# Retiming of the GLA layer: gate starts, key transposes, mixed value products and sums, and how far output weights are prepared ahead

A Trainium2 kernel in Tile, reviewed for correctness before it was run.

## The reference

~~~python
import jax, jax.numpy as jnp
from jax import lax
import numpy as np
D_MODEL = 1024
BATCH = 1
SEQ = 1024
DEPTH = 2
N_MIXERS = 2
NORM_EPS = 1e-5
DILATED_GROUPS = ((128, 1), (512, 4), (2048, 16))
N_GROUPS = len(DILATED_GROUPS)
ATTN_HEADS = 8
HEAD_DIM = D_MODEL // ATTN_HEADS
ATTN_WIDTH = ATTN_HEADS * HEAD_DIM
ATTN_IN = N_GROUPS * 3 * ATTN_WIDTH
ATTN_BLOCK = 128
ROPE_THETA = 10000.0
GLA_HEADS = 4
GLA_KEY_DIM = D_MODEL // 2
GLA_VAL_DIM = D_MODEL
GLA_DK = GLA_KEY_DIM // GLA_HEADS
GLA_DV = GLA_VAL_DIM // GLA_HEADS
GLA_GATE_RANK = 16
GLA_GATE_NORMALIZER = 16.0
GLA_CHUNK = 64
GLA_IN = 2 * GLA_KEY_DIM + 2 * GLA_VAL_DIM + GLA_GATE_RANK
D_FF = 4 * D_MODEL
kernel_name = "hybrid_dilated_attn_gla_sqrelu"
def rmsnorm(x, w):
    xf = x.astype(jnp.float32)
    y = xf * lax.rsqrt(jnp.mean(xf * xf, axis=-1, keepdims=True) + NORM_EPS)
    return (y * w.astype(jnp.float32)).astype(x.dtype)
def rope_tables(seq_len, dim):
    pos = jnp.arange(seq_len, dtype=jnp.float32)
    inv_freq = ROPE_THETA ** (-jnp.arange(0, dim, 2, dtype=jnp.float32) / dim)
    ang = pos[:, None] * inv_freq[None, :]
    return jnp.cos(ang), jnp.sin(ang)
def apply_rope(t, cos, sin):
    tf = t.astype(jnp.float32)
    half = tf.shape[-1] // 2
    t1, t2 = tf[..., :half], tf[..., half:]
    c = cos[None, :, None, :]
    s = sin[None, :, None, :]
    return jnp.concatenate([t1 * c - t2 * s, t2 * c + t1 * s], axis=-1)
def dilated_group_attention(q, k, v, dil, n_back):
    B, S, H, D = q.shape
    L = S // dil
    def to_res(t):
        return t.reshape(B, L, dil, H, D).transpose(0, 2, 3, 1, 4)
    C = min(ATTN_BLOCK, L)
    nb = -(-L // C)
    Lp = nb * C
    K = n_back + C
    qr = jnp.pad(to_res(q), ((0, 0), (0, 0), (0, 0), (0, Lp - L), (0, 0)))
    qr = qr.reshape(B, dil, H, nb, C, D)
    kv_pad = ((0, 0), (0, 0), (0, 0), (n_back, Lp - L), (0, 0))
    kr = jnp.pad(to_res(k), kv_pad)
    vr = jnp.pad(to_res(v), kv_pad)
    idx = jnp.arange(nb)[:, None] * C + jnp.arange(K)[None, :]
    kb = kr[:, :, :, idx, :]
    vb = vr[:, :, :, idx, :]
    s = jnp.einsum('bzhnqd,bzhnkd->bzhnqk', qr, kb)
    qi = jnp.arange(C)[:, None]
    kj = jnp.arange(K)[None, :]
    rel = qi - kj + n_back
    key_idx = jnp.arange(nb)[:, None, None] * C + kj[None] - n_back
    mask = (rel >= 0) & (rel <= n_back) & (key_idx >= 0)
    s = jnp.where(mask, s, -jnp.inf)
    m = jnp.max(s, axis=-1, keepdims=True)
    p = jnp.exp(s - m)
    l = jnp.sum(p, axis=-1)
    o = jnp.einsum('bzhnqk,bzhnkd->bzhnqd', p, vb) / l[..., None]
    lse = m[..., 0] + jnp.log(l)
    o = o.reshape(B, dil, H, Lp, D)[:, :, :, :L]
    o = o.transpose(0, 3, 1, 2, 4).reshape(B, S, H, D)
    lse = lse.reshape(B, dil, H, Lp)[:, :, :, :L]
    lse = lse.transpose(0, 3, 1, 2).reshape(B, S, H)
    return o, lse
def dilated_attention(h, w_in, w_out):
    B, S, _ = h.shape
    qkv = (h @ w_in).reshape(B, S, N_GROUPS, 3, ATTN_HEADS, HEAD_DIM)
    cos, sin = rope_tables(S, HEAD_DIM)
    outs, lses = [], []
    for g, (window, dil) in enumerate(DILATED_GROUPS):
        q = apply_rope(qkv[:, :, g, 0], cos, sin) * (HEAD_DIM ** -0.5)
        k = apply_rope(qkv[:, :, g, 1], cos, sin)
        v = qkv[:, :, g, 2].astype(jnp.float32)
        o_g, lse_g = dilated_group_attention(q, k, v, dil, window // dil)
        outs.append(o_g)
        lses.append(lse_g)
    alpha = jax.nn.softmax(jnp.stack(lses, axis=0), axis=0)
    o = jnp.sum(alpha[..., None] * jnp.stack(outs, axis=0), axis=0)
    return o.reshape(B, S, ATTN_WIDTH).astype(h.dtype) @ w_out
def gla_mixer(h, w_in, w_gate_up, b_gate, norm_w, w_out):
    B, S, _ = h.shape
    nc = S // GLA_CHUNK
    proj = h @ w_in
    s1 = GLA_KEY_DIM
    s2 = 2 * GLA_KEY_DIM
    s3 = s2 + GLA_VAL_DIM
    s4 = s3 + GLA_VAL_DIM
    q, k, v = proj[..., :s1], proj[..., s1:s2], proj[..., s2:s3]
    g_out, gate_lr = proj[..., s3:s4], proj[..., s4:]
    gk = gate_lr @ w_gate_up + b_gate
    log_a = jax.nn.log_sigmoid(gk.astype(jnp.float32)) / GLA_GATE_NORMALIZER
    def chunked(t, d):
        t = t.astype(jnp.float32).reshape(B, nc, GLA_CHUNK, GLA_HEADS, d)
        return t.transpose(0, 3, 1, 2, 4)
    qc = chunked(q, GLA_DK) * (GLA_DK ** -0.5)
    kc = chunked(k, GLA_DK)
    vc = chunked(v, GLA_DV)
    b = jnp.cumsum(chunked(log_a, GLA_DK), axis=-2)
    b_last = b[..., -1:, :]
    q_t = qc * jnp.exp(b)
    k_t = kc * jnp.exp(-b)
    causal = jnp.tril(jnp.ones((GLA_CHUNK, GLA_CHUNK), dtype=bool))
    A = jnp.where(causal, jnp.einsum('bhncd,bhnsd->bhncs', q_t, k_t), 0.0)
    o_intra = jnp.einsum('bhncs,bhnsv->bhncv', A, vc)
    U = jnp.einsum('bhncd,bhncv->bhndv', kc * jnp.exp(b_last - b), vc)
    decay = jnp.exp(b_last[..., 0, :])
    def step(state, inp):
        u, a = inp
        return a[..., None] * state + u, state
    init = jnp.zeros((B, GLA_HEADS, GLA_DK, GLA_DV), jnp.float32)
    _, s_prev = lax.scan(step, init, (jnp.moveaxis(U, 2, 0), jnp.moveaxis(decay, 2, 0)))
    s_prev = jnp.moveaxis(s_prev, 0, 2)
    o = o_intra + jnp.einsum('bhncd,bhndv->bhncv', q_t, s_prev)
    o = o.transpose(0, 2, 3, 1, 4).reshape(B, S, GLA_HEADS, GLA_DV)
    o = rmsnorm(o, norm_w)
    gate = jax.nn.silu(g_out.astype(jnp.float32)).reshape(B, S, GLA_HEADS, GLA_DV)
    o = (o * gate).reshape(B, S, GLA_VAL_DIM).astype(h.dtype)
    return o @ w_out
def sq_relu_mlp(h, w_up, w_down):
    a = jax.nn.relu(h @ w_up)
    return (a * a) @ w_down
def setup_inputs(seed: int = 0) -> dict:
    key = jax.random.key(seed)
    ks = jax.random.split(key, 16)
    n_attn = (DEPTH + 1) // N_MIXERS
    n_gla = DEPTH // N_MIXERS
    def w(k, shape, fan_in):
        return jax.random.normal(k, shape, jnp.float32) * (fan_in ** -0.5)
    def gain(k, shape):
        return 1.0 + 0.02 * jax.random.normal(k, shape, jnp.float32)
    return {
        "x": jax.random.normal(ks[0], (BATCH, SEQ, D_MODEL), jnp.float32),
        "norm_mix_w": gain(ks[1], (DEPTH, D_MODEL)),
        "norm_mlp_w": gain(ks[2], (DEPTH, D_MODEL)),
        "final_norm_w": gain(ks[3], (D_MODEL,)),
        "attn_w_in": w(ks[4], (n_attn, D_MODEL, ATTN_IN), D_MODEL),
        "attn_w_out": w(ks[5], (n_attn, ATTN_WIDTH, D_MODEL), ATTN_WIDTH),
        "gla_w_in": w(ks[6], (n_gla, D_MODEL, GLA_IN), D_MODEL),
        "gla_w_gate_up": w(ks[7], (n_gla, GLA_GATE_RANK, GLA_KEY_DIM), GLA_GATE_RANK),
        "gla_b_gate": 0.02 * jax.random.normal(ks[8], (n_gla, GLA_KEY_DIM), jnp.float32),
        "gla_norm_w": gain(ks[9], (n_gla, GLA_DV)),
        "gla_w_out": w(ks[10], (n_gla, GLA_VAL_DIM, D_MODEL), GLA_VAL_DIM),
        "mlp_w_up": w(ks[11], (DEPTH, D_MODEL, D_FF), D_MODEL),
        "mlp_w_down": w(ks[12], (DEPTH, D_FF, D_MODEL), D_FF),
    }
def reference(x, norm_mix_w, norm_mlp_w, final_norm_w, attn_w_in, attn_w_out,
              gla_w_in, gla_w_gate_up, gla_b_gate, gla_norm_w, gla_w_out,
              mlp_w_up, mlp_w_down):
    for i in range(DEPTH):
        h = rmsnorm(x, norm_mix_w[i])
        j = i // N_MIXERS
        if i % N_MIXERS == 0:
            x = x + dilated_attention(h, attn_w_in[j], attn_w_out[j])
        else:
            x = x + gla_mixer(h, gla_w_in[j], gla_w_gate_up[j], gla_b_gate[j],
                              gla_norm_w[j], gla_w_out[j])
        h = rmsnorm(x, norm_mlp_w[i])
        x = x + sq_relu_mlp(h, mlp_w_up[i], mlp_w_down[i])
    return rmsnorm(x, final_norm_w)
_drawn_inputs = setup_inputs
def setup_inputs(seed=0):
    import zlib
    import numpy as np
    out = dict(_drawn_inputs(seed))
    spreads = {}
    factors = {'norm_mix_w': 2.924,
     'final_norm_w': 9.054,
     'gla_b_gate': 8.0,
     'gla_norm_w': 20.291,
     'norm_mlp_w': 2.728}
    for name, (base, spread) in spreads.items():
        noise = np.random.default_rng([zlib.crc32(name.encode()), seed]).standard_normal(out[name].shape)
        drawn = base * np.exp(spread * noise) if base else spread * noise
        out[name] = __import__('jax').numpy.asarray(drawn.astype(out[name].dtype))
    for name, factor in factors.items():
        out[name] = (out[name] * factor).astype(out[name].dtype)
    return out
~~~

## The kernel before

This version passed the check below.

Parts that the change does not touch are left out, as marked.

~~~python
import math
from collections import deque
from contextlib import ExitStack
import concourse.bass as bass
import concourse.tile as tile
from concourse import mybir
from concourse._compat import with_exitstack
F32 = mybir.dt.float32
F32R = mybir.dt.float32r
BF16 = mybir.dt.bfloat16
U32 = mybir.dt.uint32
AF = mybir.ActivationFunctionType
OP = mybir.AluOpType
AX = mybir.AxisListType
PSUM = bass.MemoryType.PSUM
DRAM = bass.MemoryType.DRAM
P = 128
D = 1024
S = 1024
NB = S // P
KT = D // P
HEADS = 8
HD = 128
AW = HEADS * HD
NG = 3
FF = 4096
EPS = 1e-5
GH = 4
DK = 128
DV = 256
RANK = 16
CH = 64
GNORM = 16.0
NEG = -1e30
RAW = 4
@with_exitstack
def hybrid_trunk(ctx, tc, x, norm_mix, norm_mlp, norm_fin, a_in, a_out, g_in, g_up, g_b, g_nw,
# ... lines 38 to 40 left out
    cst = ctx.enter_context(tc.tile_pool(name="cst", bufs=1))
    wk = ctx.enter_context(tc.tile_pool(name="wk", bufs=1))
    psp = ctx.enter_context(tc.tile_pool(name="psp", bufs=8, space=PSUM))
    drp = ctx.enter_context(tc.tile_pool(name="drp", bufs=1, space=DRAM))
    ctx.enter_context(tc.manual_schedule())
    def h8(shape, dt, name):
        return wk.tile(shape, dt, name=name, tag="h8", bufs=12)
    def k4(shape, dt, name):
        return wk.tile(shape, dt, name=name, tag="k4", bufs=25)
    def t2(shape, dt, name):
        return wk.tile(shape, dt, name=name, tag="t2", bufs=8)
    def r6(shape, name):
        return wk.tile(shape, F32, name=name, tag="r6", bufs=1)
    def sm(shape, name):
        return wk.tile(shape, F32, name=name, tag="sm", bufs=19)
    def bank(name):
        return psp.tile([P, 512], F32, name=name, tag="ps", bufs=8)
# ... lines 58 to 60 left out
    steps = deque()
    def later(n, fn):
        timed.append((now[0] + n, fn))
    def run_due():
# ... lines 65 to 88 left out
    class Weights:
        def __init__(self):
# ... lines 91 to 95 left out
            self.freed = 0
            self.limit = 5
            self.second = dve
            self.parts = {}
# ... lines 100 to 133 left out
        def pump(self):
            while self.ndma < min(self.nprep + RAW, len(self.slots)):
                self.dma()
            n = min(2, len(self.slots) - self.nprep, self.limit - self.nprep + self.freed)
            if n == 2:
                self.prep(dve)
# ... lines 140 to 149 left out
    W = Weights()
    def cols(w, c0, n, k0=0, nk=KT):
        return w.rearrange("(kt p) c -> p kt c", p=P)[:, k0:k0 + nk, c0:c0 + n]
    def add_two(w, c0, c1):
        W.add(cols(w, c0, 128))
        W.add(cols(w, c1, 128))
    def add_rows(w, k0, by=None):
        for k in range(2):
            W.add(w[P * (k0 + k):P * (k0 + k + 1), :], by and by(k0 + k))
    a_in, a_out, g_in, g_out = a_in[0], a_out[0], g_in[0], g_out[0]
    def plan_gla():
        W.add(cols(g_in, 3072, RANK))
        for h in range(GH):
            add_two(g_in, 512 + DK * h, DK * h)
        for k in range(0, KT, 2):
            add_rows(g_out, k, lambda kt: gnw[:, kt % 2:kt % 2 + 1])
    ident = cst.tile([P, P], F32, name="ident")
    masks = cst.tile([P, 384], F32, name="masks")
# ... lines 168 to 181 left out
    def rstd_of(ss, n, scale):
        v = sm([P, n], "v")
        y = sm([P, n], "y")
        t = sm([P, n], "t")
        dve.tensor_scalar(v, ss, scale, EPS, op0=OP.mult, op1=OP.add)
        act.activation(t, v, AF.Ln)
        act.activation(y, t, AF.Exp, scale=-0.5)
        dve.tensor_tensor(t, y, y, op=OP.mult)
        dve.tensor_tensor(t, t, v, op=OP.mult)
        dve.tensor_scalar(t, t, -0.5, 1.5, op0=OP.mult, op1=OP.add)
        dve.tensor_tensor(y, y, t, op=OP.mult)
        return y
    def row_rstd(rows):
        n = len(rows)
        ss = sm([P, n], "ss")
        for i, r in enumerate(rows):
            junk = t2([P, D], BF16, "junk")
            act.activation(junk, r, AF.Square, accum_out=ss[:, i:i + 1])
        return rstd_of(ss, n, 1.0 / D)
    def norm_scale(rows, wbc, order=(0, 512), step=512, y=None):
        y = row_rstd(rows) if y is None else y
        xn = [k4([P, D], F32, "xn") for _ in rows]
        for c in order:
            sl = slice(c, c + step)
            for i, r in enumerate(rows):
                dve.scalar_tensor_tensor(xn[i][:, sl], r[:, sl], y[:, i:i + 1], wbc[:, sl], op0=OP.mult, op1=OP.mult)
        return xn
    def transpose_pair(src, hi, lo):
        ps = bank("pT").rearrange("p (k t) -> p k t", k=2)
        for k in range(2):
            for i in range(2):
                pe.transpose(ps[:, k, 128 * i:128 * i + 128], src(k, i), ident)
        split(hi, lo, ps)
    def dense_T(w, hT, half, done, more=None):
        ps = bank("pd")
        for kt in range(KT):
            a, b = hT[half][kt // 4].parts(kt % 4)
            mm3(ps, w[0][:, kt, :], w[1][:, kt, :], a, b, kt == 0, kt == KT - 1)
            if kt == 3:
                tick()
            if more and kt == 1 and steps:
                steps.popleft()()
            if more and kt == 5:
                more()
        done(ps)
        tick()
    class Split:
        def __init__(self, hi, lo):
            self.hi, self.lo = hi, lo
        @staticmethod
        def at(tiles, k):
            n = 4 // len(tiles)
            return tiles[k // n][:, k % n, :]
        def parts(self, k):
            return self.at(self.hi, k), self.at(self.lo, k)
    def pieces(c, *sets):
        n = max(len(s) for s in sets)
        sl = slice(256 * c, 256 * c + 256)
        for j in range(n):
            yield tuple(s[j][:, :, sl] if len(s) == n else s[0][:, 2 * j:2 * j + 2, sl] for s in sets)
    class Halves:
        def __init__(self, xs, wbc, up, spill):
            self.xs, self.wbc, self.up, self.spill = xs, wbc, up, spill
            self.xn, self.y = {}, {}
            one = lambda name, dt: [h8([P, 4, 512], dt, name)]
            self.one = one
            self.two = lambda name, dt: [k4([P, 2, 512], dt, name) for _ in range(2)]
            self.a = {}
        def rstd(self, p):
            self.y[p] = row_rstd([self.xs[p][:, 0, :], self.xs[p][:, 1, :]])
        def norm(self, p, order=(0, 512), step=512):
            self.xn[p] = norm_scale([self.xs[p][:, 0, :], self.xs[p][:, 1, :]], self.wbc, order, step,
                                    self.y.pop(p, None))
            if self.spill is not None:
                sp.dma_start(self.spill[256 * p:256 * p + 256, :].rearrange("(i p) d -> p i d", p=P), self.xs[p])
        def turn(self, p, pairs=(0, 2, 1, 3)):
            if p % 2 == 0 and (p // 2, 0) not in self.a:
                for k in range(2):
                    self.a[p // 2, k] = self.one("a", F32)
# ... lines 261 to 269 left out
        def split(self, name, src, c, hi, lo):
            h = self.up.h
            if name not in h:
                h[name] = Split(hi(name + "h", F32R), lo(name + "l", F32R))
            s = h[name]
# ... lines 275 to 281 left out
        def cut(self, name, c):
# ... lines 283 to 286 left out
            small = name in ("s2", "s3", "s4")
            self.split(name, src, c, self.two if small and self.up.small else self.one, self.two if small else self.one)
        def sum3(self):
            a = self.a
# ... lines 291 to 335 left out
        def finish(self):
# ... lines 337 to 342 left out
            self.sum2(0)
            up.done(0, P1)
            up.first_stage(2)
            up.product(0, P2)
# ... lines 347 to 354 left out
            up.product(3, P2)
            up.done(1, P1)
            self.sum1(1)
            self.sum2(1)
            split("s2", self.s2, self.two)
            up.add(0, P2)
            up.add(1, P2)
            up.done(2, P1)
            split("s1", self.s1, self.one)
            up.squared(0, P2)
# ... lines 365 to 368 left out
            up.add(2, P2)
            up.done(3, P1)
            self.sum3()
            up.squared(2, P2)
            up.stage(0, 4)
            up.product(0, P5)
            split("s3", a[0, 0], self.two)
            up.done(0, P6)
            up.stage(0, 5)
            up.stage(0, 6)
# ... lines 379 to 381 left out
            split("a22", a[1, 1], self.one)
            up.done(1, P6)
            up.squared(3, P2)
            up.stage(1, 4)
            up.product(1, P5)
            up.stage(1, 5)
            up.product(0, P7)
            up.done(0, P7)
            up.product(0, P4)
            up.stage(1, 6)
# ... lines 392 to 396 left out
            up.product(1, P7)
            up.done(1, P7)
            split("s4", a[0, 1], self.two)
            up.squared(0, P4)
# ... lines 401 to 404 left out
            up.squared(1, P4)
            up.done(2, P6)
            up.product(2, P5)
            up.stage(2, 5)
# ... lines 409 to 412 left out
            up.squared(0, P3)
            up.sums(0)
    NP = FF // 256
    ORDER = ("a12", "a11", "s1", "s2", "s4", "s3", "a22")
    KEEP = ("a11", "a12", "a22", "s1", "s2", "s3", "s4")
    class Up:
        OPERANDS = ("a11", "a12", "s2", "s1", "s3", "a22", "s4")
# ... lines 420 to 489 left out
        def product(self, p, s, ks=range(4)):
# ... lines 491 to 497 left out
            b = "XYXVXZV"[s]
            first = s in (0, 1, 3, 5)
            if first and ks[0] == 0:
                st[b] = bank("p" + b)
            for k in ks:
                xh, xl = h.parts(k)
                for n, (u, v) in enumerate(((wh, xh), (wh, xl), (wl, xh))):
                    pe.matmul(st[b], u[:, k, :], v, start=first and k + n == 0, stop=k == 3 and n == 2,
                              skip_group_check=True)
        def copy(self, p, name):
# ... lines 508 to 510 left out
        def square(self, r):
            act.activation(r, r, AF.Relu)
            act.activation(r, r, AF.Square)
        def done(self, p, s):
            st = self.st[p]
            if s == 0:
# ... lines 517 to 553 left out
        def store(self, p, i, t):
            sp.dma_start(acts[p // 2][i:i + t.shape[1], p % 2].rearrange("i p c -> p i c"), t)
        def sums(self, p):
            st = self.st.pop(p)
            c11, c12, rb = st["c11"], st["c12"], st["rb"]
# ... lines 559 to 566 left out
        def run(self, tail):
            self.product(2, 4)
            self.stage(3, 2)
            self.product(2, 5)
            self.done(2, 4)
            self.stage(3, 3)
            self.done(1, 6)
            self.load(4)
            self.product(2, 6)
# ... lines 576 to 579 left out
            self.product(3, 2)
            self.done(3, 2)
            self.squared(2, 5)
            self.add(2, 6)
            self.sums(1)
            self.product(3, 3)
            self.squared(2, 6)
            self.stage(4, 0)
            self.stage(4, 2)
            self.product(3, 4)
            self.done(3, 4)
            self.stage(4, 1)
            self.stage(4, 3)
            self.load(5)
            self.product(3, 5)
            self.add(3, 5)
            self.sums(2)
            self.squared(3, 5)
            self.stage(4, 4)
# ... lines 599 to 601 left out
            for p in range(4, NP):
                for s in range(7):
                    self.product(p, s)
                    if s == 0:
# ... lines 606 to 608 left out
                        else:
                            self.done(p, 0)
                    if (p, s) == (4, 1):
                        self.squared(p - 1, 6)
                    if s == 1:
                        self.sums(p - 1)
                        self.load(p + 2)
                    if (p, s) == (4, 2):
                        self.add(4, 1)
                    elif s > 0 and (p, s) != (4, 1):
                        self.done(p, s - 1)
                    if (p, s) == (4, 3):
                        self.squared(4, 1)
# ... lines 622 to 625 left out
        def end(self):
            self.done(NP - 1, 6)
            self.sums(NP - 1)
    act.preload_act_table_set("natural_log_exp_and_others")
    og = [drp.tile([S, NG, HD + 2], F32, name=f"og{h}") for h in range(HEADS)]
    oscr = drp.tile([S, D], F32, name="oscr")
    xscr = drp.tile([S, D], F32, name="xscr")
    xmid = drp.tile([S, D], F32, name="xmid")
    acts = [drp.tile([7, 2, P, 512], F32, name=f"acts{m}") for m in range(8)]
    vscr = drp.tile([S, NG, AW], F32, name="vscr")
    gvscr = drp.tile([S, D], F32, name="gvscr")
    ggscr = drp.tile([S, D], F32, name="ggscr")
    class Values:
        STEPS = 14 * NG
        small = False
        BLOCKS = ((1, 0), (0, 0), (0, 1), (1, 1), (1, 1), None, (1, 0))
# ... lines 642 to 686 left out
        def rounded(self, n):
            if n not in self.t:
                self.total(n)
            t = self.t.pop(n)
# ... lines 691 to 698 left out
        def product(self, n, blocks=range(4)):
            g, q, m = self.place(n)
            s = "BABABAB"[q]
            fresh = q in (0, 1, 2, 6)
            if fresh and m == 0 and blocks[0] == 0:
                self.acc[s] = [bank("p" + s) for _ in range(4)]
            th, tl = self.cut[n]
# ... lines 706 to 726 left out
        def made(self, c, g, rows, cols):
            sp.dma_start(vscr[rows, g, cols], c)
        def sums(self, n):
            g, q, m = self.place(n)
            if q == 0 and g and m == 0:
# ... lines 732 to 752 left out
    class Mixed(Values):
        STEPS = 28
# ... lines 755 to 786 left out
        def close(self):
            if self.last is not None:
                c, rows, cols, d, e = self.last
                dve.tensor_tensor(d, d, e, op=OP.mult)
# ... lines 791 to 808 left out
    def load_values(g, h):
        v = k4([P, NB, HD], F32, "v")
        c = slice(HD * h, HD * h + HD)
        if g == 0:
# ... lines 813 to 821 left out
    class Attention:
# ... lines 823 to 881 left out
        def plan(self, c, points, turn, values):
# ... lines 883 to 885 left out
            for j in range(4):
                t = c + points[j]
                at(t, lambda j=j: self.scores(j), 2)
                at(t + 1 + (j % 2 and points[j] == points[j - 1]), lambda j=j: self.soft(j), 2)
                at(c + turn[j], lambda j=j: self.turn(j), 3)
                at(c + values[j], lambda j=j: self.values(j), 4)
    class Heads(Up):
        SLOTS = (0, 1, 3, 2, 6, 4, 5)
        flat = HEADS * NG
        def __init__(self, h):
            self.h = h
            self.raw, self.raw1, self.part, self.t, self.st = {}, {}, {}, {}, {}
            self.count = HEADS * NG
            self.w = a_in.rearrange("(kt p) (b c) -> p kt b c", p=P, c=AW)
            self.dst = {}
        def load(self, p):
# ... lines 902 to 908 left out
        def column(self, p, b, half, bank_, e):
# ... lines 910 to 915 left out
            def turn():
                sl = slice(512 * half, 512 * half + 512)
                if (p, b) not in self.dst:
                    self.dst[p, b] = k4([P, S], F32, ("qT", "kT")[b])
                dst = self.dst[p, b]
# ... lines 921 to 924 left out
                else:
# ... lines 926 to 928 left out
                    dve.tensor_tensor(o, c.rearrange("p (m r) -> p r m", r=r),
                                       w.rearrange("p (m r) -> p r m", r=r), op=OP.add)
            at(clock[0] + (3 if p == self.count - 1 and half else 4), turn, 6)
        def remain(self, fn):
            if self.behind:
# ... lines 934 to 969 left out
        POINTS = (8, 8, 12, 12), (12, 12, 16, 16), (16, 16, 18, 18)
        SINGLE = (8, 10, 12, 14), (12, 14, 16, 18), (14, 16, 18, 20)
# ... lines 972 to 978 left out
    def merge_load(h, half):
        rows = (h8([P, 4, NG, HD + 2], F32, "rows") if h == HEADS - 1 and half else
                r6([P, 4, NG, HD + 2], "rows"))
        sp.dma_start(rows, og[h][512 * half:512 * half + 512].rearrange("(t p) g c -> p t g c", p=P))
# ... lines 983 to 1004 left out
    def merge(rows, d, e, z):
# ... lines 1006 to 1009 left out
        return merge_join(rows, dve)
    def merges(h, done):
        rows, part = {}, {}
        def load(half):
# ... lines 1014 to 1016 left out
        def finish(half):
            done(h, half, merge(rows.pop(half), *part.pop(half)))
        return load, start, finish
    oT1 = {}
    def second(n, kp):
        if (n, kp) not in oT1:
            oT1[n, kp] = (k4([P, 2, 512], F32R, "o1h"), k4([P, 2, 512], F32R, "o1l"))
        return oT1[n, kp]
# ... lines 1025 to 1052 left out
    def plan_merges(h, c):
# ... lines 1054 to 1061 left out
        for half in range(2):
            t = c + 9 + 11 * half
            at(t, lambda half=half: load(half))
            if half and h == HEADS - 2:
                t += 9
            at(t + 4, lambda half=half: weigh(half), 9)
# ... lines 1068 to 1072 left out
    vals = Values()
    for p in range(NB // 2):
        t = h8([P, 2, D], F32, "x0")
        for i in range(2):
# ... lines 1077 to 1117 left out
    vals.total(5)
    vals.sums(2)
    hs.sum1(1)
    hs.cut("s1", 1)
    vals.sums(3)
    vals.rounded(5)
    vals.product(3, [2, 3])
# ... lines 1125 to 1132 left out
    hs.cut("s2", 1)
    vals.sums(4)
    vals.sums(5)
    vals.remain(6)
    vals.load(8)
# ... lines 1138 to 1145 left out
    for n in range(6, 8):
        vals.sums(n)
        vals.load(n + 4)
        vals.product(n)
# ... lines 1150 to 1157 left out
    for n in range(8, vals.STEPS):
# ... lines 1159 to 1168 left out
        if n == vals.STEPS - 1:
            heads.stage(0, 2)
            heads.stage(0, 3)
        vals.sums(n)
        vals.prep(n + 2)
        vals.load(n + 5)
# ... lines 1175 to 1177 left out
    class Turned:
# ... lines 1179 to 1182 left out
        def load_x(self, tb):
            if tb < NB and tb not in self.loaded:
                self.loaded.add(tb)
                while len(self.xs) < 4:
# ... lines 1187 to 1197 left out
    for p in range(heads.count):
        h, g = divmod(p, NG)
        if g == 1 and h:
            plan_merges(h - 1, 14 * p)
        if p == heads.count - 1:
# ... lines 1203 to 1214 left out
    def drain_to(mark):
        while mark not in reached:
            steps.popleft()()
            now[0] += 1
# ... lines 1219 to 1238 left out
        steps.extend([advance] * 40)
    tail()
    def out_proj(layer, wbc_row, o, up):
        oT, xs, load_x = o.t, o.xs, o.load_x
        load_x(0)
        load_x(1)
        rate[0] = 2 - layer
        W.limit = 4
        o.turn(0)
        w = W.take(4)
        def add_block(tb, lhs, w, n, quiet=False):
            last = tb == NB - 1 and n == 1
            ps = bank("pd")
            for k in range(4):
                a, b = lhs(k)
                wh, wl = w[k]
                mm3(ps, a, b, wh[:, 512 * n:512 * n + 512], wl[:, 512 * n:512 * n + 512], k == 0, k == 3)
                if last:
                    W.free(1)
            xx = xs[tb // 2][:, tb % 2, 512 * n:512 * n + 512]
            dve.tensor_tensor(xx, ps, xx, op=OP.add)
            if quiet:
                W.pump()
            else:
                tick()
        for tb in range(NB):
            if tb % 2 == 0:
                o.turn(tb // 2 + 1)
                if layer and tb < 4:
                    o.o.append(ahead_k4(tb // 2 + 2))
            load_x(tb + 2)
            if tb == (NB - 4 if layer else 3):
                W.limit = 6
            for n in range(2):
                add_block(tb, lambda k: tuple(t[k // 2][:, k % 2, 128 * tb:128 * tb + 128] for t in oT), w, n, layer == 0 and tb == NB - 1 and n == 1)
        drain_to((layer, 0))
        W.limit = 5
        w = W.take(4)
        wbc = load_norm_w(wbc_row)
        st = Halves(xs, wbc, up, xmid)
        for tb in range(NB):
            if tb == 2:
                drain_to((layer, 1))
            for n in range(2):
                if n:
                    st.middle(tb)
                add_block(tb, lambda k: tuple(t[:, k % 2, 128 * (tb % 4):128 * (tb % 4) + 128]
                                              for t in oT1[tb // 4, k // 2]), w, n)
            st.after(tb)
        oT1.clear()
        rate[0] = 1
        st.finish()
    class Down:
        def __init__(self, i, next_norm, spill):
            self.w = m_down[i].rearrange("(m j k p) c -> m k p j c", j=2, k=2, p=P)
            self.next_norm, self.spill = next_norm, spill
            self.sin, self.raw, self.cut = {}, {}, {}
            self.br, self.tc, self.xs = [], [], [None] * 4
            self.acc = {}
            self.fin = {}
        def fetch(self, n):
            if n < 56:
                q, m = divmod(n, 8)
                t = self.sin[n] = k4([P, 2, 512], F32, "sin")
                sp.dma_start(t, acts[m][KEEP.index(ORDER[q])].rearrange("j p c -> p j c"))
        def load(self, n):
            if n >= 56:
# ... lines 1306 to 1346 left out
        def product(self, n, blocks=range(4)):
            q, m = divmod(n, 8)
            s = "BABABAB"[q]
            fresh = q in (0, 1, 2, 6)
            if fresh and m == 0:
                self.acc[s] = [bank("p" + s) for _ in range(4)]
            sh, sl, th, tl = self.cut[n]
            for k in range(2):
                for t in blocks:
                    c = slice(128 * t, 128 * t + 128)
                    for v, (a, b) in enumerate(((sh, th), (sh, tl), (sl, th))):
                        pe.matmul(self.acc[s][t], a[:, k, c], b[:, k, :], start=fresh and m + k + v == 0,
                                  stop=m == 7 and k == 1 and v == 2, skip_group_check=True)
        def add(self, s, half, t, n):
            tb = 4 * half + t
# ... lines 1362 to 1376 left out
        def run(self):
            ADDS = (None, ("B", 0, 0), ("A", 0, 0), ("B", 1, 1), ("A", 0, 1), ("B", 0, 1), ("A", 1, 0))
            for n in range(54):
                q, m = divmod(n, 8)
                if q and m < 4:
                    s, half, c = ADDS[q]
                    self.add(s, half, m, c)
# ... lines 1384 to 1395 left out
        def hook(self, n):
            if n == 40:
                self.wbc = load_norm_w(self.next_norm)
            if self.spill is not None:
                if n == 46:
                    self.mixed = Mixed()
# ... lines 1402 to 1445 left out
        def run_end(self):
            for t in range(4):
                self.product(54, [t])
                self.product(55, [t])
                self.add("B", 1, t, 0)
                if self.spill is not None:
                    self.between(t)
                    continue
# ... lines 1454 to 1462 left out
                    dst = out[0, 512 + 128 * u:640 + 128 * u, :]
                    k = u % 2
                    act.activation(o[:, :512], o[:, :512], AF.Copy, scale=y[:, k:k + 1])
                    sp.dma_start(dst[:, :512], o[:, :512])
                    dve.tensor_scalar(o[:, 512:], o[:, 512:], y[:, k:k + 1], None, op0=OP.mult)
                    sp.dma_start(dst[:, 512:], o[:, 512:])
    def mlp(i, up, next_norm, spill):
        d = Down(i, next_norm, spill)
        up.run(d.early)
        up.end()
        d.run()
        d.run_end()
        return d
    up = Up(0)
    out_proj(0, norm_mlp[0], turned, up)
    down = mlp(0, up, norm_mix[1], xscr)
    gc = r6([P, 1158], "gc")
    gup, reset, gnw = gc[:6 * RANK, 0:512], gc[:, 512:1024], gc[:, 1156:1158]
    gm, bgate = gc[:, 1024:1152].bitcast(U32), gc[:, 1152:1156]
    sp.dma_start(gm, gmask)
    sp.dma_start(bgate, g_b[0].rearrange("(h p) -> p h", p=P))
    for i in range(6):
        sp.dma_start(gup[RANK * i:RANK * i + RANK, :], g_up[0])
    sp.dma_start(gnw, g_nw[0].rearrange("(j p) -> p j", p=P))
    pool.memset(reset, 1.0)
    pool.memset(reset.rearrange("p (c s) -> p c s", s=CH)[:, :, 0:1], 0.0)
    def gla_values():
        hs, m = down.hs, down.mixed
        m.product(0)
        hs.turn(2)
        m.prep(3)
        m.load(4)
        m.product(1, [0, 1])
        hs.turn(3)
        m.product(1, [2, 3])
        m.load(5)
        hs.sum1(0)
        hs.cut("s1", 0)
        m.sums(2)
        m.product(2)
        m.prep(4)
        hs.sum1(1)
        hs.cut("s1", 1)
        m.load(6)
        m.sums(3)
        m.product(3)
        m.prep(5)
        for c in range(2):
            hs.sum2(c)
        hs.cut("s2", 0)
        m.load(7)
        m.total(6)
        for n in range(4, m.STEPS):
            if n != 13:
                m.guard()
                m.close()
            m.sums(n)
            if n == 4:
                hs.cut("s2", 1)
            m.prep(n + 2)
            m.load(n + (4 if n < 5 else 5))
            if n == 4:
                m.load(9)
            m.product(n)
            if n == 4:
                hs.sum4()
                hs.cut("s4", 0)
            elif n == 5:
                hs.cut("s4", 1)
                hs.sum3()
                hs.cut("s3", 0)
            elif n == 6:
                hs.cut("s3", 1)
                hs.cut("a22", 0)
            elif n == 7:
                hs.cut("a22", 1)
            if n != 13:
                m.logs()
                if n >= 7:
                    m.begin()
            if n + 3 < m.STEPS:
                m.total(n + 3)
            if n == 22:
                plan_gla()
                W.limit = 3
            if n in (20, 21):
                hs.cut("a21", n - 20)
            if n >= 24:
                W.pump()
        for t in range(4):
            m.add("c21", "B", t, 1)
        return [[m.h["a11"], m.h["a12"]], [m.h["a21"], m.h["a22"]]]
    def load_head(scr, h, name):
        t = h8([P, NB, DV], F32, name)
        sp.dma_start(t, scr.rearrange("(b p) c -> p b c", p=P)[:, :, DV * h:DV * h + DV])
        return t
    def gla_unit(h, V, G, q_m, k_m, q_s, kd, dec):
# ... lines 1560 to 1566 left out
        def u_step(b):
            if b == NB - 1:
                return
            ps = bank("pU")[:, :DV]
# ... lines 1571 to 1579 left out
        def o_step(b):
# ... lines 1581 to 1591 left out
            def scaled():
                r = rstd_of(ss, 2, 1.0 / DV)
                for k in range(2):
                    dve.scalar_tensor_tensor(y[:, k, :], po[k], r[:, k:k + 1], G[:, b - 1 + k, :],
                                             op0=OP.mult, op1=OP.mult)
                if h == GH - 1:
                    head3[b // 2] = y
                else:
                    sp.dma_start(oscr[128 * b - 128:128 * b + 128, DV * h:DV * h + DV].rearrange("(i p) c -> p i c", p=P), y)
            later(1, scaled)
        def start():
            a_step(0)
            a_step(1)
            u_step(0)
        def pair(b):
            for i in range(2):
                o_step(b + i)
            for i in range(2):
                if b + 1 + i < NB:
                    u_step(b + 1 + i)
        def pause():
            pass
        steps.append(start)
        for p in range(NB // 2):
            def s(p=p):
                if h == GH - 1:
                    head2[p] = load_y(p)
                pair(2 * p)
            steps.append(s)
            if p in ((0, 2) if h < GH - 1 else (0,)):
                steps.append(pause)
            elif h == GH - 1 and p < 3:
                steps.append(lambda p=p - 1: t_y(p))
        if h == GH - 1:
            steps.append(lambda: reached.add((1, 0)))
            for p in (2, 3):
# ... lines 1628 to 1640 left out
    def gates(h, half, dec):
# ... lines 1642 to 1647 left out
        def exp(o, t, sign):
            act.activation(o, t, AF.Exp, scale=sign / GNORM)
        def first():
            ps = bank("pg")
            pe.matmul(ps, gu[:, DK * h:DK * h + DK], lrT[:, 512 * half:512 * half + 512], start=True, stop=True)
# ... lines 1653 to 1662 left out
        def third():
# ... lines 1664 to 1672 left out
            dve.tensor_tensor(d[:, 2, :], d[:, 0, :], d[:, 1, :], op=OP.mult)
        first()
        later(2, second)
        later(3, third)
        return eb, es
    ready = {}
    def start_gates(n):
        if n < 2 * GH:
            h, half = divmod(n, 2)
            if half == 0:
                ready[h] = (sm([P, 3, NB], "dec"), {})
            ready[h][1][half] = gates(h, half, ready[h][0])
    def gla_keys(h):
        dec, got = ready[h]
        w = W.take(2)
        q_m = k4([P, NB, P], F32, "q_m")
        k_m = k4([P, NB, P], F32, "k_m")
        q_s = k4([P, NB, P], F32, "q_s")
        kd = k4([P, NB, DK], F32, "kd")
        for half in range(2):
            eb, es = got.pop(half)
            bl = slice(4 * half, 4 * half + 4)
            d = [dec[:, c, bl].unsqueeze(2).to_broadcast([P, 4, CH]) for c in range(2)]
            bs = lambda t: t.rearrange("p (b s) -> p b s", s=P)
            def k_done(ps, bl=bl, eb=eb, es=es, d=d):
                kdT = t2([P, 4, P], F32, "kdT")
                dve.tensor_tensor(k_m[:, bl, :], bs(ps), bs(eb[:, 1, :]), op=OP.mult)
                dve.tensor_tensor(kdT[:, :, :CH], k_m[:, bl, :CH], d[1], op=OP.mult)
                dve.tensor_tensor(kdT[:, :, CH:], bs(ps)[:, :, CH:], bs(es)[:, :, CH:], op=OP.mult)
                def kd_T():
                    pk = bank("pk").rearrange("p (b d) -> p b d", d=DK)
                    for i in range(4):
                        pe.transpose(pk[:, i, :], kdT[:, i, :], ident)
                    act.activation(kd[:, bl, :], pk, AF.Copy)
                later(2, kd_T)
            def q_done(ps, bl=bl, eb=eb, es=es, d=d):
                dve.scalar_tensor_tensor(q_m[:, bl, :], bs(ps), DK ** -0.5, bs(eb[:, 0, :]), op0=OP.mult, op1=OP.mult)
                dve.tensor_tensor(q_s[:, bl, CH:], q_m[:, bl, CH:], d[0], op=OP.mult)
                dve.scalar_tensor_tensor(q_s[:, bl, :CH], bs(ps)[:, :, :CH], DK ** -0.5, bs(es)[:, :, :CH],
                                         op0=OP.mult, op1=OP.mult)
            start_gates(2 * h + half + 1)
            if h == GH - 1 and half:
                ol.extend(ahead_k4(p) for p in range(2))
            dense_T(w[0], hT, half, k_done)
            if h == GH - 1 and half:
                turn1.append(Turned(ol, xscr))
            dense_T(w[1], hT, half, q_done, half and (lambda: [t.turn(0) for t in turn1]))
        W.free(2)
        return q_m, k_m, q_s, kd, dec[:, 2, :]
    ol, turn1 = [], []
    hT = gla_values()
    W.take(1)
    AM = k4([P, NB, P], F32, "AM")
    pool.memset(AM, 0.0)
    lg = h8([P, S + 512], F32R, "lg")
    lrT, gu = lg[:6 * RANK, :S], lg[:6 * RANK, S:]
    mid, last = slice(2 * RANK, 4 * RANK), slice(4 * RANK, 6 * RANK)
    act.activation(gu, gup, AF.Copy)
    dve.tensor_tensor(gu[mid], gup[mid], gu[mid].bitcast(F32), op=OP.subtract)
    for half in range(2):
        ps = bank("pd")
        for kt in range(KT):
            if half and kt == 2:
                start_gates(0)
            for n, t in enumerate(hT[half][kt // 4].parts(kt % 4)):
                pe.matmul(ps[:6 * RANK, :], W.both[:, kt, :], t, start=kt + n == 0, stop=kt + n == KT)
            if kt == 3:
                tick()
        l = lrT[:, 512 * half:512 * half + 512]
        act.activation(l, ps[:6 * RANK, :], AF.Copy)
        dve.tensor_tensor(l[last], ps[last, :], l[last].bitcast(F32), op=OP.subtract)
        tick()
    W.free(1)
    W.limit = 4
    for h in range(GH):
        rows = []
        later(3, lambda: rows.extend((load_head(gvscr, h, "V"), load_head(ggscr, h, "gG"))))
        got = gla_keys(h)
        gla_unit(h, *rows, *got)
    W.limit = 5
    up = Up(1)
    out_proj(1, norm_mlp[1], turn1[0], up)
    mlp(1, up, norm_fin, None)
_INS = ["x", "norm_mix_w", "norm_mlp_w", "final_norm_w", "attn_w_in", "attn_w_out", "gla_w_in",
        "gla_w_gate_up", "gla_b_gate", "gla_norm_w", "gla_w_out", "mlp_w_up", "mlp_w_down"]
def _tables():
    import numpy as np
    inv = (10000.0 ** (-np.arange(0, HD, 2, dtype=np.float64) / HD)).astype(np.float32)
    ang = (np.arange(S, dtype=np.float32)[:, None] * inv[None, :]).astype(np.float32)
    cos, sin = np.cos(ang).T, np.sin(ang).T
    tab = np.empty((P, 2, S), np.float32)
    tab[:64, 0], tab[64:, 0] = cos, cos
    tab[:64, 1], tab[64:, 1] = sin, -sin
    q = np.arange(P)[:, None]
    k = np.arange(256)[None, :]
    msk = np.zeros((P, 384), np.float32)
    rel = P + q - k
    msk[:, :256] = np.where((rel >= 0) & (rel <= P), 0.0, NEG)
    m = np.arange(P)[None, :]
    msk[:, 256:] = np.where((m <= q) & ((q - m) % 2 == 0), 0.0, NEG)
    s, c = np.arange(P)[:, None], np.arange(P)[None, :]
    gmask = (s <= c).astype(np.uint32)
    return {"tab": tab, "msk": msk, "gmask": gmask, "ident": np.eye(P, dtype=np.float32)}
def kernel(**inputs):
    import numpy as _np
    import concourse.bacc as _bacc
    import concourse.tile as _tile
    from concourse import mybir as _mybir
    from concourse.bass_utils import run_bass_kernel_spmd as _run
# ... lines 1782 to 1784 left out
    for name, a in given:
        arrays[f"in_{name}_dram"] = a
        args.append(nc.dram_tensor(f"in_{name}_dram", a.shape, _mybir.dt.from_np(a.dtype), kind="ExternalInput").ap())
    args.append(nc.dram_tensor("out_0_dram", (1, S, D), F32, kind="ExternalOutput").ap())
# ... lines 1789 to 1793 left out
~~~

## The change

The change aims to remove stalls around the gated-linear-attention layer. It starts the first two gate computations a little later, so that TensorE does not wait on the low-rank gate input, and delays the first key transpose by one tick. It finishes one value product before the last transpose and evacuates one sum earlier. It raises the prepared-weight limit during the last head and at the end of the first output-projection half, so that `g_out` rows are ready when they are taken.

~~~diff
--- before.py
+++ after.py
@@ -211,9 +211,9 @@
         for k in range(2):
             for i in range(2):
                 pe.transpose(ps[:, k, 128 * i:128 * i + 128], src(k, i), ident)
         split(hi, lo, ps)
-    def dense_T(w, hT, half, done, more=None):
+    def dense_T(w, hT, half, done, more=None, first=None):
         ps = bank("pd")
         for kt in range(KT):
             a, b = hT[half][kt // 4].parts(kt % 4)
             mm3(ps, w[0][:, kt, :], w[1][:, kt, :], a, b, kt == 0, kt == KT - 1)
@@ -222,8 +222,10 @@
             if more and kt == 1 and steps:
                 steps.popleft()()
             if more and kt == 5:
                 more()
+            if first and kt == 2:
+                first()
         done(ps)
         tick()
     class Split:
         def __init__(self, hi, lo):
@@ -1268,8 +1270,10 @@
                     o.o.append(ahead_k4(tb // 2 + 2))
             load_x(tb + 2)
             if tb == (NB - 4 if layer else 3):
                 W.limit = 6
+            if tb == NB - 1 and layer:
+                W.limit = 8
             for n in range(2):
                 add_block(tb, lambda k: tuple(t[k // 2][:, k % 2, 128 * tb:128 * tb + 128] for t in oT), w, n, layer == 0 and tb == NB - 1 and n == 1)
         drain_to((layer, 0))
         W.limit = 5
@@ -1492,10 +1496,10 @@
         hs.turn(2)
         m.prep(3)
         m.load(4)
         m.product(1, [0, 1])
+        m.product(1, [2, 3])
         hs.turn(3)
-        m.product(1, [2, 3])
         m.load(5)
         hs.sum1(0)
         hs.cut("s1", 0)
         m.sums(2)
@@ -1515,10 +1519,12 @@
         for n in range(4, m.STEPS):
             if n != 13:
                 m.guard()
                 m.close()
-            m.sums(n)
+            if n != 5:
+                m.sums(n)
             if n == 4:
+                m.sums(5)
                 hs.cut("s2", 1)
             m.prep(n + 2)
             m.load(n + (4 if n < 5 else 5))
             if n == 4:
@@ -1703,18 +1709,20 @@
                     pk = bank("pk").rearrange("p (b d) -> p b d", d=DK)
                     for i in range(4):
                         pe.transpose(pk[:, i, :], kdT[:, i, :], ident)
                     act.activation(kd[:, bl, :], pk, AF.Copy)
-                later(2, kd_T)
+                later(3 if h + half == 0 else 2, kd_T)
             def q_done(ps, bl=bl, eb=eb, es=es, d=d):
                 dve.scalar_tensor_tensor(q_m[:, bl, :], bs(ps), DK ** -0.5, bs(eb[:, 0, :]), op0=OP.mult, op1=OP.mult)
                 dve.tensor_tensor(q_s[:, bl, CH:], q_m[:, bl, CH:], d[0], op=OP.mult)
                 dve.scalar_tensor_tensor(q_s[:, bl, :CH], bs(ps)[:, :, :CH], DK ** -0.5, bs(es)[:, :, :CH],
                                          op0=OP.mult, op1=OP.mult)
-            start_gates(2 * h + half + 1)
+            late = h + half == 0
+            if not late:
+                start_gates(2 * h + half + 1)
             if h == GH - 1 and half:
                 ol.extend(ahead_k4(p) for p in range(2))
-            dense_T(w[0], hT, half, k_done)
+            dense_T(w[0], hT, half, k_done, None, late and (lambda: start_gates(1)))
             if h == GH - 1 and half:
                 turn1.append(Turned(ol, xscr))
             dense_T(w[1], hT, half, q_done, half and (lambda: [t.turn(0) for t in turn1]))
         W.free(2)
@@ -1731,9 +1739,9 @@
     dve.tensor_tensor(gu[mid], gup[mid], gu[mid].bitcast(F32), op=OP.subtract)
     for half in range(2):
         ps = bank("pd")
         for kt in range(KT):
-            if half and kt == 2:
+            if half and kt == 4:
                 start_gates(0)
             for n, t in enumerate(hT[half][kt // 4].parts(kt % 4)):
                 pe.matmul(ps[:6 * RANK, :], W.both[:, kt, :], t, start=kt + n == 0, stop=kt + n == KT)
             if kt == 3:
@@ -1744,8 +1752,10 @@
         tick()
     W.free(1)
     W.limit = 4
     for h in range(GH):
+        if h == GH - 1:
+            W.limit = 6
         rows = []
         later(3, lambda: rows.extend((load_head(gvscr, h, "V"), load_head(ggscr, h, "gG"))))
         got = gla_keys(h)
         gla_unit(h, *rows, *got)
~~~

## The check

The check is the build for the chip, then a run in the instruction-level simulator with its race detector on. The run must end, and the outputs must be finite and agree with the reference within bounds. The ways it can end:

A. it passes
B. a data race: two accesses to the same memory (SBUF, PSUM or DRAM) that nothing orders, a PSUM bank conflict among them
C. a semaphore race: a wait that different increments can meet, or an increment or clear that is not ordered with a wait and can change what the wait sees
D. deadlock or hang: instructions wait on each other for ever, whether the build finds the cycle, the simulator stops, or the run times out
E. NaN or inf turns up in an output or on the way
F. wrong values: finite, but they differ from the reference by more than the check allows
G. a read of memory that was never written or still holds another tile's data, or an access out of bounds
H. the build refuses the kernel: no space, an operand or instruction that the hardware rules do not allow, or a check of the builder such as low-precision accumulation
I. the chip stops the program with an error

## The review, before the run

**Weight lookahead in the last head (least trusted).** `pump` keeps up to `RAW` = 4 raw weights ahead and prepares up to `limit - nprep + freed`, two per call. A prepared weight is a high and a low fp32r tile of 4 KB each. The 4 KB tag is `k4` with `bufs=25`. `h8` cannot hold weights: `hT` takes 8 of its 12 slots, `lg` 1, and `V`/`gG` 2 per head. The bodies of `dma` and `prep` are not shown, so this placement is inferred from sizes.

`k4` on entry to `gla_keys(3)`:
- `AM` takes 1 and head 2's `q_m, k_m, q_s, kd` take 4.
- Head 3's two weights take 4 and raw weights take 4.
- The first `eb` takes 1, for a total of 14.

With the old limit of 4:
- Tick 1 prepares two rows, giving 16, and `k_m` makes 17.
- Tick 2 loads two raws, giving 19.
- `kd`, the second `eb`, `q_m` and `q_s` bring it to 23.
- In half 1 one `eb` is gone and `ol` adds 2, giving 24. It fits.

With `W.limit = 6`:
- Tick 2 also prepares rows 2 and 3, giving 21.
- Tick 3 loads the last two raws, giving 23.
- `kd` makes 24 and the second `eb` 25.
- `q_done(3,0)` then first writes `q_m`, number 26, and `q_s`, number 27.

Nothing can release a slot first:
- `eb(3,0)` is last read by the `q_m` instruction itself.
- Head 3's weights are still needed by half 1.
- Raw rows 4–7 wait for the limit.
- Head 2's four tiles need its remaining steps. Its steps are start, s0, pause, s1, s2, pause, s3, at one per tick, so only the first three have been popped.

Those steps need VectorE work queued behind the blocked `q_m` write. That is a circular slot wait. By this count the old configuration had one spare slot at its fullest, and the new limit asks for up to four more.

The `V`/`gG` loads at tick 3 bring `h8` to 12 of 12, with `lg` no longer needed. The two new raw loads in that tick may queue behind them on SP.

**Limit 8 at `tb == NB - 1`.** Only eight `g_out` rows exist, so at most 16 weight tiles and no raws remain. With 8 `oT1` tiles that is 24, or 25 during preparation. Head 3's tiles are gone by then. It fits.

**Gate 0 start moved from kt 2 to kt 4.** It now starts after the kt==3 tick. If a tick advances `now` once and then runs what is due, `second` fires at the kt==3 tick of the first `dense_T`. `third` fires at that call's final tick, after `k_done`. Previously `third` fired just before `k_done`. `k_done` reads `eb[:, 1, :]`, `es` and `d[1]`. If these are written only in `third`, they are read before their write. The bodies of `second` and `third` are not shown. This is the second suspicion.

**Gate 1 start.** `first` at kt 2 is before the kt==3 tick, so its due times are unchanged. `got.pop(1)` comes a half later. `lrT` half 1 is already emitted. When `late` is false the argument is `False` and nothing is called. Safe.

**`kd_T` at 3 ticks.** Its source `kdT` stays live one tick longer. `u_step(0)` comes only after `gla_keys` returns. Safe.

**`m.sums(5)` at trip 4.** It runs once, and trip 5 skips it. The products it evacuates are complete. The attention stage also issues `vals.sums(4)` and `vals.sums(5)` back to back. The remaining doubt is `logs`/`close` state, but `begin` starts only at trip 7.

**`product(1, [2, 3])` before `turn(3)`.** The operands `cut[1]` were already used for blocks 0 and 1. The order within the accumulation is unchanged. Safe.

**Races and numerics.** There are no hand-written semaphores in the change, and dependencies are tracked automatically. Arithmetic and dtypes are unchanged.

Chances: A 28%, B 1%, C 1%, D 46%, E 2%, F 4%, G 12%, H 5%, I 1%.
Forecast: D

## The result

The version deadlocked.

~~~text
DeadlockException: Deadlock detected!
Tile Sb_15735 (needed by I-15736, InstTensorScalarPtr from kernel.py::1584) is waiting for a slot of tag 'k4' of pool 'wk' (bufs=25); all of that tag's slots are held by AM_14660, Sb_15600, eb_15562, k_m_15559, kd_15242, kd_15561, q_m_15558, q_s_15241, q_s_15560, raw_15644, raw_15646, raw_15701, raw_15703, whi_15283, whi_15287, whi_15602, whi_15606, whi_15648, whi_15652, wlo_15284, wlo_15288, wlo_15603, wlo_15607, wlo_15649, wlo_15653.
If the tiles on a line above must be live at the same time, raise bufs= for their tag or give some of them another tag.
  line 1799, in kernel: with _tile.TileContext(nc) as tc:
~~~

## The repair

A later version passed the same check. Against the failing version:

~~~diff
--- before.py
+++ after.py
@@ -1738,29 +1738,27 @@
     act.activation(gu, gup, AF.Copy)
     dve.tensor_tensor(gu[mid], gup[mid], gu[mid].bitcast(F32), op=OP.subtract)
     for half in range(2):
         ps = bank("pd")
         for kt in range(KT):
             if half and kt == 4:
                 start_gates(0)
             for n, t in enumerate(hT[half][kt // 4].parts(kt % 4)):
                 pe.matmul(ps[:6 * RANK, :], W.both[:, kt, :], t, start=kt + n == 0, stop=kt + n == KT)
-            if kt == 3:
+            if kt == 3 + half:
                 tick()
         l = lrT[:, 512 * half:512 * half + 512]
         act.activation(l, ps[:6 * RANK, :], AF.Copy)
         dve.tensor_tensor(l[last], ps[last, :], l[last].bitcast(F32), op=OP.subtract)
         tick()
     W.free(1)
     W.limit = 4
     for h in range(GH):
-        if h == GH - 1:
-            W.limit = 6
         rows = []
         later(3, lambda: rows.extend((load_head(gvscr, h, "V"), load_head(ggscr, h, "gG"))))
         got = gla_keys(h)
         gla_unit(h, *rows, *got)
     W.limit = 5
     up = Up(1)
     out_proj(1, norm_mlp[1], turn1[0], up)
     mlp(1, up, norm_fin, None)
 _INS = ["x", "norm_mix_w", "norm_mlp_w", "final_norm_w", "attn_w_in", "attn_w_out", "gla_w_in",
~~~

## Which parts matter

Each of these was run through the same check:

- only the part of the repair at lines 1747 to 1747 (from `if kt == 3:`) of the failing version: deadlocked, as before
- only the part of the repair at lines 1756 to 1757 (from `if h == GH - 1:`) of the failing version: read memory that it had not written, or went out of bounds ("RuntimeError: Attempt to read data for sbuf tensor eb_14694 (id: 2010) accessed memory that's potentially conflicting with /   - dh_14446 (line 49, id: 1982)")

## Why

The cause is one added pair of lines: `if h == GH - 1:` and `W.limit = 6`. They raise the number of weights kept prepared during the last head. The `k4` tag, `bufs=25`, has no room for the extra tiles there.

The count follows from `pump`. It loads raws up to `self.nprep + RAW`. It prepares `min(2, len(self.slots) - self.nprep, self.limit - self.nprep + self.freed)` weights. When `gla_keys(3)` begins, only head 3's own two weights are prepared and not freed. With limit 6:

- The first tick prepares two `g_out` rows, since 6 − 2 leaves room for four.
- The second tick loads two raws and prepares two more rows, since 6 − 4 is 2.
- The third tick loads the last two raws and prepares nothing.

The tile numbers show this order: whi_15602 and whi_15606; then raw_15644, raw_15646, whi_15648 and whi_15652; then raw_15701 and raw_15703. With limit 4 the second tick would prepare nothing. Rows 2 and 3 would stay raw, four raws would still be live, and four fewer tiles would be held.

The 25 holders are:

- `AM`: 1
- head 3's weights (whi_15283 and the three after it): 4
- `g_out` rows 0 to 3, high and low: 8
- raws of rows 4 to 7: 4
- head 3's `q_m`, `k_m`, `q_s`, `kd`: 4
- eb_15562, created right after those four, so the one from `start_gates(7)`: 1
- head 2's q_s_15241 and kd_15242: 2
- Sb_15600: 1

The waiter is Sb_15735. Line 1584 of the failing file is line 1578 of the earlier one (the hunk headers give an offset of six there). That lies inside `u_step`, in lines left out.

In code order the waiter comes after the third tick's raws. It also comes after head 3's first `q_done`, because q_m_15558 and q_s_15560 are first written there and already hold slots.

Every holder's last use comes later in the code:

- `q_s`, `kd` and the earlier `Sb` belong to head 2, whose remaining steps include the waiting one.
- eb_15562 and head 3's weights are needed by half 1.
- Head 3's four tiles are needed by head 3's own steps.
- The raws wait for more `pump` room.
- The rows wait for `out_proj`.

The waiter would be number 26. With limit 4 it would be number 22.

Removing the limit lines removes the deadlock. The run with only that part no longer deadlocks. The run with only `if kt == 3 + half:` deadlocks as before. Removal is a true cure: it cuts the demand, at the price of the lookahead.

The other repaired line cures a second fault, which the deadlock hid. The run without it read eb_14694 while its bytes could still be those of dh_14446. Counting 32 tiles and instructions after AM_14660 (memset, `lg`, two for `gu`, two banks, 24 matmuls, two evacuations) reaches `start_gates(0)`, so this is most likely that call's `eb`.

The change moved that call from kt 2 to kt 4, past the kt 3 tick, so its `later(3, third)` falls one tick later. If each tick advances `now` once, that is after `done(ps)` of the first `dense_T`, where `k_done` reads `eb`. With `kt == 3 + half`, half 1's tick follows the start again and the old spacing returns.

The later version keeps the rest of the change (limit 8, the delayed `kd_T`, the moved product and sum, the late gate 1) and passes.

The bodies of `tick`, `u_step`, `second` and `third` are left out. Which step of head 2 made each `Sb`, and which instruction read `eb` too early, are therefore not settled.

## On a chip

The deadlock is found while the kernel is built, so this version never reaches a chip; the circular need for a 26th slot is a property of the code, not a whim of the checker. The hidden early read of `eb` would probably make a chip compute with stale bytes, which rests on the tool message and the code order and was not run on a chip.

## The review in hindsight

The review was right, and the step that decided it was following `pump` tick by tick: "Tick 2 also prepares rows 2 and 3" and "Tick 3 loads the last two raws". The tile numbers confirm both, and limit 6 cost four extra tiles as it said.

It named the wrong waiter. It expected head 3's `q_m` as number 26, but q_m_15558 and q_s_15560 had slots, and the waiter was an `Sb` tile of a head 2 step. It kept head 2's `q_m` and `k_m` and the first `eb` as holders, and the printed list contains none of them. It counted no `Sb` tile. The lines that would settle these points are left out, so this is no fault of reading.

Its second suspicion, gate 0 moved past the kt 3 tick so that `k_done` reads `eb` before `third`, agrees with the fault that surfaced once the limit was put back. It was rightly ranked behind the slot count.

## What to carry to other kernels

When a change raises a prefetch or prepare-ahead limit, recount the shared tag tick by tick at its fullest moment, including tiles of the unit before that are still draining. A limit raised by two weights cost four slots here, because each prepared weight has a high and a low tile while the raw lookahead stays full. When a start moves past a point that advances a delay counter, check every delayed write against its first reader. A build that stops on one fault can hide another, so rerun after each part of a repair.
